# A change to a kernel

A Trainium2 kernel in raw Bass. Each change is traced through the code before it is run; then its result is given, and at the end why.

## The inputs

From the reference program:

~~~python
D_MODEL = 1024
BATCH = 1
SEQ = 512
DEPTH = 2
GRID_W = 64
CTX_LEN = 256
N_EVEN = (DEPTH + 1) // 2
N_ODD = DEPTH // 2
EPS = 1e-6
ML_HEADS = 4
ML_DK = 64
ML_DV = 128
ML_CHUNK = 64
SC_WIDTH = D_MODEL // 2
CONV_K = 3
HYB_SIZES = (ML_HEADS * ML_DK, ML_HEADS * ML_DK, ML_HEADS * ML_DV, ML_HEADS * ML_DV, 4 * ML_HEADS, SC_WIDTH, SC_WIDTH, SC_WIDTH)
HYB_IN = sum(HYB_SIZES)
HYB_OUT = ML_HEADS * ML_DV + SC_WIDTH
ATT_HEADS = 16
KV_HEADS = 4
HEAD_DIM = 64
ATT_IN = (ATT_HEADS + 2 * KV_HEADS) * HEAD_DIM
Q_BLOCK = 128
ROPE_THETA = 10000.0
MLP_HIDDEN = 4 * D_MODEL
DEPTH_2 = 1
CHUNK = 64
N_MEM = 256
SB_HEADS = 8
SB_HEAD_DIM = 64
SB_WIDTH = SB_HEADS * SB_HEAD_DIM
SB_BLOCK = 128
CONV_CH = 256
CONV_WIDTH = 31
SSM_CH = 256
SSM_GROUP = 16
SSM_GROUPS = SSM_CH // SSM_GROUP
SSM_STATE = 64
MIX_WIDTH = SB_WIDTH + CONV_CH + SSM_CH
IN_PROJ = 3 * SB_WIDTH + 2 * CONV_CH + SSM_CH
XA_HEADS = 4
XA_HEAD_DIM = D_MODEL // XA_HEADS
XA_WIDTH = XA_HEADS * XA_HEAD_DIM
def setup_inputs(seed=0):
    out = dict(first_inputs(seed))
    for name, value in second_inputs(seed + 1).items():
        if name != "x":
            out[name + "_2"] = value
    return out
def setup_inputs(seed=0):
    import zlib
    import numpy as np
    out = dict(_drawn_inputs(seed))
    spreads = {}
    factors = {'mlstm_norm_g': 6.261,
     'q_norm_g': 8.0,
     'k_norm_g': 8.0,
     'norm_mix_g_2': 6.666,
     'sb_q_norm_g_2': 8.0,
     'sb_k_norm_g_2': 8.0,
     'conv_dw_b_2': 7.826,
     'conv_ln_g_2': 8.0,
     'conv_ln_b_2': 8.0,
     'ssm_lam_re_2': 8.0,
     'ssm_lam_im_2': 3.111,
     'ssm_log_dt_2': 4.075,
     'ssm_b_re_2': 4.426,
     'ssm_b_im_2': 4.128,
     'ssm_c_re_2': 4.698,
     'ssm_c_im_2': 4.089,
     'branch_norm_g_2': 7.237,
     'norm_xa_g_2': 8.0,
     'norm_mem_g_2': 8.0,
     'xa_q_norm_g_2': 8.0,
     'xa_k_norm_g_2': 8.0,
     'norm_ffn_g_2': 8.0}
    for name, (base, spread) in spreads.items():
        noise = np.random.default_rng([zlib.crc32(name.encode()), seed]).standard_normal(out[name].shape)
        drawn = base * np.exp(spread * noise) if base else spread * noise
        out[name] = __import__('jax').numpy.asarray(drawn.astype(out[name].dtype))
    for name, factor in factors.items():
        out[name] = (out[name] * factor).astype(out[name].dtype)
    return out
~~~

## The kernel

This version passes the check below. Parts that the changes do not touch are left out, as marked.

~~~python
from contextlib import ExitStack
import numpy as np
import concourse.bass as bass
from concourse import mybir
F32 = mybir.dt.float32
F32R = mybir.dt.float32r
ALU = mybir.AluOpType
ACT = mybir.ActivationFunctionType
AX = mybir.AxisListType
P = 128
D = 1024
KC = D // P
NCTX = 256
NX = 512
NT = NCTX + NX
# ... lines 16 to 28 left out
TILE = KC * P
# ... lines 30 to 36 left out
C_ONE, C_ID, C_BLK, C_MF, C_MB, C_TRI, C_NEG, C_MS = range(8)
# ... lines 38 to 46 left out
PC = column_numbers([("ada_b", 96), ("n1g", 16), ("n2g", 16), ("conv_w", 12), ("mn_g", 4), ("gate_b", 4),
# ... lines 48 to 69 left out
def first(kind, nth=0):
# ... lines 71 to 80 left out
def block_program(nc, wstream, adastream, xin, mem, cvec, pcols, consts, ropes, ssm, small, out):
    stack = ExitStack()
    with stack:
        sems = {}
        def S(name):
            if name not in sems:
                sems[name] = stack.enter_context(nc.semaphore(name))
            return sems[name]
        base = nc.sbuf_base + (-nc.sbuf_base) % 64
        at = [base]
        def sb(name, shape, dt=F32, offset=None):
            size = 4 * int(np.prod(shape[1:]))
            if offset is None:
                offset = at[0]
                at[0] += size + (-size) % 32
            assert offset + size <= nc.sbuf_usable_end, (name, offset, size)
            return nc.alloc_sbuf_tensor_at(name, shape, dt, offset=offset)
        X = sb("X", [P, KC, NT])
# ... lines 99 to 110 left out
        MOD = sb("MOD", [P, 2, ADA_CHUNKS, 2])
# ... lines 112 to 114 left out
        AT = sb("AT", [P, KC, 2])
# ... lines 116 to 119 left out
        arena = at[0]
        HID = sb("HID", [P, HID_CHUNKS, 2, NT], F32R)
        T1 = sb("T1", [P, 2, NT])
        T2 = sb("T2", [P, 2, NT])
        ACC = sb("ACC", [P, NT])
        RS = sb("RS", [P, NT])
        SQ = T1
# ... lines 127 to 138 left out
        PS = nc.alloc_psum_tensor("PS", [P, 8, 512], F32)
        def const(i, rows=P, cols=P):
            return CST[0:rows, i, 0:cols]
        def pc(col, n=1, rows=P):
            return PCT[0:rows, col:col + n]
        def H(k):
            return (HA if k < 4 else HB)[:, k % 4]
        def bank(slot, r):
            return PS[:, 2 * slot, 0:NCTX] if r == "c" else PS[:, 2 * slot + 1, 0:NX]
# ... lines 148 to 153 left out
        def of_norm(n, step, value):
            order = ["0a", "0b", "1a", "1b", "2a", "2b", "2c"]
            if step in ("sq", "acc"):
                order.insert(3, "2m")
            elif step in ("scaled", "hi", "lo"):
                order.insert(4, "2m")
            def count(x):
                if step == "acc" and x not in ("0a", "2m"):
# ... lines 162 to 167 stand in the diff
            lo, hi = span(regions)
            return range(lo // P, hi // P)
        per = {"T": 16, "A": 8, "V": 8}
        freed_by = {"A": [0], "V": [0]}
        for _, who in PLAN:
            who = "V" if who == "W" else who
            for e in "AV":
                freed_by[e].append(freed_by[e][-1] + (e == who))
# ... lines 176 to 191 left out
        at_ = [arena + 71936]
# ... lines 193 to 206 left out
        REC = tiny("REC", [P, 2, ML_HEADS])
# ... lines 208 to 283 left out
        CH = sb("CH", [P, 2, NX + 32], offset=arena + 49152)
# ... lines 285 to 304 left out
        RSG = sb("RSG", [P, 3, NX], offset=arena + 61440)
        XQ = sb("XQ", [P, KC, NX], offset=arena + 16384)
        SQ3 = sb("SQ3", [P, 2, NX], offset=arena + 32768)
        HR3 = sb("HR3", [P, 2, NX], offset=arena + 36864)
        HT3 = sb("HT3", [P, 2, NX], offset=arena + 40960)
        XP = sb("XP", [P, 2, NCTX], offset=arena + 45056)
        XT = sb("XT", [P, 2, 2, NX], offset=arena + 49152)
        VB = sb("VB", [P, 2, NT], offset=arena + 61440)
        (R_DT, R_MAG, R_TH, R_COS, R_SIN, R_FR, R_FI, R_W0C, R_W7N, R_W7C, R_W7S, R_T0, R_T1, R_T2, R_T3, R_AR,
         R_AI, R_LR, R_M4) = range(19)
        def prm(i, c=None):
            return PRM[:, i, :] if c is None else PRM[:, i, c:c + 1]
        MIX_ORDER = [4, 5, 0, 1, 2, 3, 6, 7]
        MIX_GROUP = [0, 0, 1, 1, 1, 1, 2, 2]
        MIX_FIRST = [1, 0, 1, 0, 0, 0, 1, 0]
# ... lines 320 to 335 left out
        HEADS3 = Head("hq", [(1 + 2 * h, [(XQ[:, 2 * h + i, :], PC["xqg"] + i) for i in range(2)], NX, C_ONE, 256)
# ... lines 337 to 342 left out
        def sb_bank(a, i, lo, hi=NX):
# ... lines 344 to 369 left out
        def _(sp):
            def load(dst, src, name):
                sp.dma_start(dst, src).then_inc(S(name), 16)
# ... lines 373 to 447 left out
            sp.wait_ge(S("tile_done"), T_OUT2)
# ... lines 449 to 490 left out
            pool.wait_ge(S("tile_done"), 25)
# ... lines 492 to 593 left out
            pool.wait_ge(S("tile_done"), T_OUT2)
# ... lines 595 to 606 left out
        def _(pe):
            seen = {}
# ... lines 609 to 648 left out
                mm.then_inc(S("tile_done"), 1)
            def gemm_pair(t, regions, src, q=0, nk=KC, ready=None, order=None):
                pe.wait_ge(S("w_lo"), q * per["T"] + t + 2)
                banks_free(t, q)
                order = order or list(range(nk))
                for k in order:
                    ready(k)
                    a = src(k)
                    for tt in (t, t + 1):
                        if k == order[0] and tt > t:
                            banks_free(tt, q)
                        for wp, ap in ((0, 0), (0, 1), (1, 0)):
                            for bk, lo, hi in parts(tt % 2, regions):
                                mm = pe.matmul(PS[:, bk, 0:hi - lo], HL[:, tt % RING, wp, k * P:(k + 1) * P], a[:, ap, lo:hi],
                                               start=(k == order[0] and (wp, ap) == (0, 0)),
                                               stop=(k == order[-1] and (wp, ap) == (1, 0)))
                        if k == order[-1]:
                            mm.then_inc(S("tile_done"), 1)
            def gemm_wide(t0, n, width, blocks, banks, ready=None):
                banks_free(t0, 0, wide=True)
                per = TILE // width
                for j in range(n):
# ... lines 671 to 678 left out
                    mm.then_inc(S("tile_done"), 1)
# ... lines 680 to 685 left out
            def gemm_banks(t0, n, blocks, banks, other=0, between=None):
                width, per = 512, TILE // 512
# ... lines 688 to 691 left out
                for j in range(n):
# ... lines 693 to 708 left out
                    mm.then_inc(S("tile_done"), 1)
# ... lines 710 to 712 left out
            def norm_sum(n, regions, squares=None):
                squares = squares or regions
                blocks, last = blocks_of(regions), blocks_of(squares)
                pe.wait_ge(S("norm_acc"), of_norm(n, "acc", KC - (n != "0a")))
                for b in blocks:
                    mm = pe.matmul(PS[:, 5, b:b + 1], ACC[:, b * P:(b + 1) * P], const(C_ONE)[:, 0:1], start=(b == blocks[0]),
                              stop=True, skip_group_check=(b != blocks[0]))
                if n != "0a":
                    keep_clock(2 if len(blocks) > 4 else 1)
                    pe.wait_ge(S("norm_sq"), of_norm(n, "sq", KC))
                for b in last if n != "0a" else ():
                    mm = pe.matmul(PS[:, 5, b:b + 1], SQ[:, (KC - 1) % 2, b * P:(b + 1) * P], const(C_ONE)[:, 0:1],
                                   start=False, stop=True, skip_group_check=True)
                mm.then_inc(S("norm_sum"), 1)
            def norm_spread(n, regions):
                if n != "0a":
                    keep_clock(2)
                pe.wait_ge(S("norm_root"), of_norm(n, "root", 1))
                for b in blocks_of(regions):
                    bk, o = (5, b) if b < NCTX // P else (6, b - NCTX // P)
                    mm = pe.matmul(PS[:, bk, o * P:(o + 1) * P], RS[:, b:b + 1].to_broadcast([P, P]), const(C_ID),
                                   start=True, stop=True)
# ... lines 735 to 740 stand in the diff
                        pe.wait_ge(S("norm_lo"), of_norm(n, "lo", k + 1))
                        seen[n] = k + 1
                return ready
            def mlp(layer, t0, regions):
                nid = f"{layer}b"
                def quarter(q, t):
                    gemm_pair(t, regions, H, ready=lambda k: pe.wait_ge(S("norm_lo"), of_norm(nid, "lo", k + 1)))
                    for j in range(2, 8):
                        gemm(t + j, regions, H)
                    for j in range(8):
                        def ready(k):
                            if j == 0:
                                pe.wait_ge(S("hid_ready"), q * 8 + 32 * layer + k + 1)
# ... lines 754 to 759 left out
            def key_turns():
                pe.wait_ge(S("free_A"), freed_by["A"][4])
# ... lines 762 to 780 left out
            def mlstm():
# ... lines 782 to 809 left out
                def sums(n):
                    d, b = ML_STEPS[n]
                    pe.wait_ge(S("masked"), n + 1)
                    if n:
                        pe.wait_ge(S("num_read"), n)
                    if n >= 2:
                        pe.wait_ge(S("state_new"), states_until(n - 1))
                    for c in range(2):
                        dst = PS[:, 4 + c, 0:2 * (ML_DV + 1)]
                        if n >= 2:
                            pe.matmul(dst, QW[:, n % 2, c, :], STATE[d][:, c, :], start=True, stop=True)
                        for i in range(2):
                            o = slice(i * (ML_DV + 1), (i + 1) * (ML_DV + 1))
                            mm = pe.matmul(dst[:, o], DT[:, n % 2, 2 * c + i, :], V1[:, b, 2 * c + i, :], start=(n < 2),
                                           stop=True, skip_group_check=(n >= 2))
                    mm.then_inc(S("summed"), 1)
                    if WITH_STATE[n]:
                        pe.wait_ge(S("k_weighted"), states_until(n + 1))
                        if n:
                            pe.wait_ge(S("state_new"), states_until(n))
                        for c in range(2):
                            pair = slice(2 * c, 2 * c + 2)
                            mm = pe.matmul(PS[:, STATE_BANK[c], 0:2 * (ML_DV + 1)],
                                           KW[:, n % 2, pair, :].rearrange("p h n -> p (h n)"),
                                           V1[:, b, pair, :].rearrange("p h n -> p (h n)"), start=True, stop=True)
                        mm.then_inc(S("state_sums"), 1)
# ... lines 836 to 873 left out
            ready = norm_ready("0a")
# ... lines 875 to 889 left out
            ready = None
# ... lines 891 to 1008 left out
            ready = norm_ready("2a")
# ... lines 1010 to 1095 left out
            def logits(c):
# ... lines 1097 to 1103 left out
                for n, (a, i) in enumerate(SB_LOGITS):
# ... lines 1105 to 1109 left out
                    mm = pe.matmul(sb_bank(a, i, lo), KS[p, c, lo:lo + P], QS[p, c, lo:NX], start=(n < 6), stop=True,
                                   skip_group_check=True)
                    if n < 2:
                        mm.then_inc(S("sb_first"), 1)
                for a, i in SB_MASKS:
                    pe.matmul(sb_bank(a, i, i * P, (i + 1) * P), const(C_ID), const(C_MS), start=False, stop=True,
                              skip_group_check=True).then_inc(S("sb_logits"), 1)
# ... lines 1117 to 1180 left out
                    mix_sum(6)
                    mix_sum(7)
                pe.wait_ge(S("mix_lo"), MIX_ORDER.index(m) + 1)
            gemm_pair(t, "x", H, ready=mix_ready, order=MIX_ORDER)
# ... lines 1185 to 1193 stand in the diff
                elif 2 <= i < 8:
                    gemm(t + i, "x", H)
                for j, job in enumerate(HEADS3.jobs):
                    if job[0] == i - 1:
                        head_sums(HEADS3, j)
# ... lines 1199 to 1231 left out
                    xa_turn(n - 2)
                if n >= 6 and n % 4 == 2:
                    xa_values((n - 6) // 4)
            gemm_pair(t, "x", H, ready=lambda k: pe.wait_ge(S("xa_low"), k + 1))
# ... lines 1236 to 1245 stand in the diff
                    def ready(k):
                        if j == 0:
                            pe.wait_ge(S("hid_ready"), 64 + before + k + 1)
                    gemm(t + 2 * n + j, "x", lambda k: HID[:, k], nk=n, ready=ready)
# ... lines 1250 to 1252 left out
        def _(act):
            def high(t, q=0):
                if isinstance(q, int) and q * per["T"] + t >= LAST_TILE:
                    return
                act.wait_ge(S(f"w_in{t % RAW_RING}"), q * (per["T"] * 16 // RAW_RING) + 16 * (t // RAW_RING + 1))
                if t >= RING or not isinstance(q, int):
                    act.wait_ge(S("tile_done"), q * per["T"] + t - RING + 1)
                act.activation(HL[:, t % RING, 0, :], RAW[:, t % RAW_RING, :], ACT.Copy).then_inc(S("w_hi"), 1)
            def tile(t, q=0):
                high(t + AHEAD, q)
                act.wait_ge(S("tile_done"), q * per["T"] + t + 1)
            def evac(t, regions, dst, func=ACT.Copy, scale=1.0, sem="free_A"):
# ... lines 1265 to 1268 left out
            def square(n, k, lo, hi, sem, value):
                act.wait_ge(S(sem), value)
                if k >= 2:
                    act.wait_ge(S("norm_acc"), of_norm(n, "acc", k - 1))
                act.activation(SQ[:, k % 2, lo:hi], X[:, k, lo:hi], ACT.Square).then_inc(S("norm_sq"), 1)
# ... lines 1274 to 1277 left out
            def norm_root(n, regions):
                act.wait_ge(S("norm_sum"), of_norm(n, "sum", 1))
                blocks = blocks_of(regions)
                r = RS[:, blocks[0]:blocks[-1] + 1]
                rsqrt([(r, PS[:, 5, blocks[0]:blocks[-1] + 1])], D, "norm_rsqrt")
                act.wait_ge(S("norm_rsqrt"), of_norm(n, "rsqrt", 1))
                act.activation(r, r, ACT.Exp, scale=-0.5).then_inc(S("norm_rsqrt"), 1)
            def norm_high(n, k, regions, bias):
                act.wait_ge(S("norm_scaled"), of_norm(n, "scaled", k + 1))
                for r in regions:
                    lo, hi = REG[r]
                    b = bias(k, "xc".index(r)) if bias else None
                    f = dict(bias=b) if bias else {}
                    a = act.activation(H(k)[:, 0, lo:hi], norm_buffer(k)[:, lo:hi], ACT.Identity if bias else ACT.Copy, **f)
                a.then_inc(S("norm_hi"), 1)
            def norm(n, regions, bias, between=None):
                for k in range(KC):
# ... lines 1295 to 1300 stand in the diff
                        tile(t0 + j, q)
                        if j >= 2:
                            act.wait_ge(S("hid_ready"), q * 8 + 32 * layer + j - 1)
                        for bk, lo, hi in parts((t0 + j) % 2, regions):
                            a = act.activation(T1[:, j % 2, lo:hi], PS[:, bk, 0:hi - lo], ACT.Relu)
                        a.then_inc(S("free_A"), 1)
                        act.wait_ge(S("free_A"), q * 8 + freed_by["A"][t0 + j] + 1)
                        lo, hi = span(regions)
                        act.activation(HID[:, j, 0, lo:hi], T1[:, j % 2, lo:hi], ACT.Square).then_inc(S("hid_hi"), 1)
# ... lines 1310 to 1322 left out
            act.activation(prm(R_DT), pc(PC["ldt"], KC), ACT.Exp).then_inc(S("prm_act"), 1)
            act.wait_ge(S("prm_dve"), 1)
            act.activation(prm(R_MAG), prm(R_T0), ACT.Exp).then_inc(S("prm_act"), 1)
            act.wait_ge(S("prm_dve"), 2)
            act.activation(prm(R_SIN), prm(R_T1), ACT.Sin)
            act.activation(prm(R_T2), prm(R_T1), ACT.Sin, scale=0.5).then_inc(S("prm_act"), 1)
# ... lines 1329 to 1331 left out
            act.activation(CVE[:, :, :], CV[:, :, :], ACT.Exp, scale=-1.0).then_inc(S("c_exp"), 1)
# ... lines 1333 to 1335 left out
            act.activation(CB[:, :, :], PS[:, 0:4, :].rearrange("p (v b) n -> p v (b n)", v=2),
                           ACT.Copy).then_inc(S("c_rows_read"), 1)
            norm_root("0a", "cx")
            for g in range(3):
# ... lines 1340 to 1342 left out
                act.activation(ROW[:, g * P:(g + 1) * P], PS[:, ROW_BANK[g], 0:P], ACT.Copy).then_inc(S("act_once"), 1)
# ... lines 1344 to 1355 left out
            for i in range(4):
# ... lines 1357 to 1361 left out
                if i == 0:
                    act.wait_ge(S("gate_rows"), 1)
                    act.activation(RB[:, :], RB[:, :], ACT.Exp, scale=-1.0).then_inc(S("gate_exp"), 1)
# ... lines 1365 to 1375 left out
                            act.wait_ge(S("tile_done"), t)
# ... lines 1377 to 1422 left out
            def first_half(n):
                d, b = ML_STEPS[n]
                act.wait_ge(S("inverse"), n + 1)
                for h in range(ML_HEADS):
                    a = act.activation(HS[:, b, h, :], numerators()[:, h // 2, h % 2, 0:ML_DV], ACT.Copy,
                                       scale=REC[:, n % 2, h:h + 1])
# ... lines 1429 to 1449 left out
            act.wait_ge(S("tile_done"), 25)
# ... lines 1451 to 1511 left out
            def head_high(j):
                act.wait_ge(S("hn_ready"), j + 1)
                act.activation(HSPLIT[j][0], HJOBS[j][2], ACT.Copy).then_inc(S("hn_high"), 1)
            for i in range(1, SLOTS + 2):
                if i < SLOTS:
                    tile(t)
                    for j, (slot, r, dst, g, _) in enumerate(HJOBS):
                        if slot != i:
                            continue
                        src = bank(t % 2, r)
# ... lines 1522 to 1526 left out
                    act.wait_ge(S("hn_square"), sum(x[0] <= i for x in HJOBS))
                    act.sem_inc(S("free_A"), 1)
# ... lines 1529 to 1541 left out
            def att_exp(g):
# ... lines 1543 to 1546 left out
                act.activation(full, halves(PS[:, 4 + g % 2, :]), ACT.Exp, scale=HEAD_DIM ** -0.5).then_inc(S("att_exp"), 1)
                act.wait_ge(S("att_exp"), g + 1)
                act.activation(high, full, ACT.Copy).then_inc(S("att_ph"), 1)
            def att_high(c):
                act.wait_ge(S("att_out"), 2 * c + 2)
                act.activation(H(c)[:, 0, NCTX:NT], RC[:, :], ACT.Copy).then_inc(S("att_high"), 1)
# ... lines 1553 to 1562 left out
            for i in range(8):
                tile(t)
                square("1b", i, NCTX, NT, "x_new", of_norm("1a", "x_new", i + 1))
                t += 1
            norm_root("1b", "cx")
            norm("1b", "x", shift((1, 3)))
            mlp(1, t, "x", "2a")
            t += 64
            def head_evac(hd, t, s, reg="x"):
                j = max(i for i in range(len(hd.jobs)) if hd.first_square[i] <= s)
                _, parts, n, _, _ = hd.jobs[j]
                dst, g = parts[s - hd.first_square[j]]
                tile(t)
# ... lines 1576 to 1583 stand in the diff
                _, _, n, _, dim = hd.jobs[j]
                act.wait_ge(S(hd.name + "_sum"), j + 1)
                if j >= 2:
                    act.wait_ge(S(hd.name + "_scaled"), j - 1)
                rsqrt([(hd.hr[:, j % 2, 0:n], PS[:, 5 + 2 * (j % 2), 0:n])], dim, hd.name + "_rsqrt")
                act.wait_ge(S(hd.name + "_rsqrt"), (3 if hd is HEADS2 else 2) * j + 1)
                act.activation(hd.hr[:, j % 2, 0:n], hd.hr[:, j % 2, 0:n], ACT.Exp,
                               scale=-0.5).then_inc(S(hd.name + "_rsqrt"), 1)
                if hd is HEADS2:
                    act.wait_ge(S(hd.name + "_rsqrt"), 3 * j + 2)
                    act.activation(hd.ht[:, j % 2, 0:n], hd.hr[:, j % 2, 0:n], ACT.Square).then_inc(S(hd.name + "_rsqrt"), 1)
            norm_root("2a", "x")
            norm("2a", "x", None)
            for i in range(2):
                tile(t)
                act.activation(UU[:, i, :].rearrange("p (i j) -> p i j", i=4),
                               bank(t % 2, "x").rearrange("p (j i) -> p i j", i=4), ACT.Copy).then_inc(S("free_A"), 1)
                t += 1
            for i in range(2):
                tile(t)
                act.activation(HT2[:, i, :], bank(t % 2, "x"), ACT.Exp, scale=-1.0).then_inc(S("free_A"), 1)
# ... lines 1605 to 1608 left out
            for i in range(17):
# ... lines 1610 to 1613 left out
                else:
# ... lines 1615 to 1617 left out
                    for b in range(4):
                        if b < 3:
                            act.wait_ge(S("bank_done"), 6 + b)
                        else:
                            act.wait_ge(S("tile_done"), t)
# ... lines 1623 to 1639 left out
            act.activation(HT2[:, 0, :], HT2[:, 0, :], ACT.Exp, scale=-0.5).then_inc(S("cv_rsqrt"), 1)
# ... lines 1641 to 1651 left out
            for g in range(4):
                act.wait_ge(S("bt_done"), g + 1)
                act.activation(BT[:, g // 2, 4 * (g % 2):4 * (g % 2) + 4, :],
                               PS[:, 4 + g % 2, :].rearrange("p (c n) -> p c n", n=P), ACT.Copy).then_inc(S("bt_ready"), 1)
# ... lines 1656 to 1659 left out
            def sb_ln(c, a):
                act.wait_ge(S("sb_abs"), 2 * c + a + 1)
                act.activation(AB[:, a], AB[:, a], ACT.Exp, scale=-1.0).then_inc(S("sb_ln"), 1)
                act.wait_ge(S("sb_ln"), 4 * c + 2 * a + 1)
                act.activation(AB[:, a], AB[:, a], ACT.Ln, bias=1.0).then_inc(S("sb_ln"), 1)
            def sb_weights(c, a):
                for i in (3, 2, 1, 0):
                    act.wait_ge(S("sb_args"), 8 * c + 4 * a + 4 - i)
                    act.activation(WT[a][:, sb_part(i)], sb_bank(a, i, i * P), ACT.Exp).then_inc(S("sb_weights"), 1)
            def state_copy(g):
                act.wait_ge(S("y_done"), g + 1)
                act.activation(X[:, 2 * g:2 * g + 2, 0:NCTX], PS[:, 7, :].rearrange("p (a n) -> p a n", n=NCTX),
                               ACT.Copy).then_inc(S("y_out"), 1)
            act.wait_ge(S("hm_scaled"), len(HEADS2.jobs))
            act.wait_ge(S("cv_act"), 1)
            for c in range(SB_PAIRS):
                for n in range(6):
                    a = sb_abs(c, n)
                a.then_inc(S("sb_abs"), 1)
                sb_ln(c, 0)
                for n in range(6, 8):
                    a = sb_abs(c, n)
                a.then_inc(S("sb_abs"), 1)
# ... lines 1683 to 1695 stand in the diff
                if c < AHEAD:
                    high(t + c)
            def mix_square(k):
                if k == 0:
# ... lines 1700 to 1706 left out
                act.activation(SQM[:, k % 2, :], mix_source(k), ACT.Square).then_inc(S("mix_square"), 1)
            def mix_root(g):
# ... lines 1709 to 1712 left out
                act.activation(RSG[:, g, :], RSG[:, g, :], ACT.Exp, scale=-0.5).then_inc(S("mix_rsqrt"), 1)
                act.wait_ge(S("mix_rsqrt"), 3 * g + 2)
                act.activation(NTM[:, g, :], RSG[:, g, :], ACT.Square).then_inc(S("mix_rsqrt"), 1)
            def mix_high(k):
                act.wait_ge(S("mix_scaled"), k + 1)
                act.activation(H(MIX_ORDER[k])[:, 0, NCTX:NT], TB[:, k % 4, :], ACT.Copy).then_inc(S("mix_hi"), 1)
            def gate(c):
                act.wait_ge(S("clamped"), CLAMPS + c + 1)
                act.activation(GT[:, c, :], GT[:, c, :], ACT.Exp, scale=-1.0).then_inc(S("glu_exp"), 1)
# ... lines 1722 to 1724 left out
                act.activation(GR[:, c, :], GR[:, c, :], ACT.Exp, scale=-1.0).then_inc(S("glu_exp"), 1)
# ... lines 1726 to 1740 left out
            mix_high(5)
            mix_square(7)
            mix_root(2)
            mix_high(6)
# ... lines 1745 to 1754 stand in the diff
                    t += 1
                for j, job in enumerate(HEADS3.jobs[:-1]):
                    if job[0] == i - 1:
                        heads_rsqrt(HEADS3, j)
            def xa_turned(n):
# ... lines 1760 to 1763 left out
                act.activation(XT[:, h % 2, :, b * P:(b + 1) * P], PS[:, 2 + n % 2, 0:NCTX].rearrange("p (k q) -> p k q", k=2),
                               ACT.Copy).then_inc(S("xa_turned"), 1)
            def xa_high(h):
                act.wait_ge(S("xa_values"), h + 1)
                for dc in range(2):
                    act.activation(H(2 * h + dc)[:, 0, NCTX:NT], PS[:, 4 + 2 * (h % 2) + dc, :],
                                   ACT.Copy).then_inc(S("xa_high"), 1)
            for n in range(16 + 3):
                if n < 16:
# ... lines 1773 to 1775 left out
                    act.activation(XP[:, n % 2, :], PS[:, n % 2, 0:NCTX], ACT.Exp, scale=256 ** -0.5,
                                   bias=SM2[:, 1, n:n + 1], accum_out=SM2[:, 2, n:n + 1]).then_inc(S("xa_exp"), 1)
                if n == 1:
                    heads_rsqrt(HEADS3, 3)
                if 2 <= n < 18:
                    xa_turned(n - 2)
                if n >= 6 and n % 4 == 2:
# ... lines 1783 to 1792 stand in the diff
            x = slice(NCTX, NT)
            def group(t, q, n, before):
                for j in range(n):
# ... lines 1796 to 1804 stand in the diff
                for j in range(8):
                    tile(t + 2 * n + j, q)
            with act.Fori(0, 2) as q:
                group(t, q, 8, 0)
            group(t + 48, 0, 6, 16)
            per.update(T=16, A=8, V=8)
        @block.vector
        def _(dve):
# ... lines 1813 to 1831 left out
            def acc_square(n, k, lo, hi):
                dve.wait_ge(S("norm_sq"), of_norm(n, "sq", k + 1))
                if k == 0:
                    a = dve.tensor_copy(ACC[:, lo:hi], SQ[:, 0, lo:hi])
                else:
                    dve.wait_ge(S("norm_acc"), of_norm(n, "acc", k))
                    a = dve.tensor_tensor(ACC[:, lo:hi], ACC[:, lo:hi], SQ[:, k % 2, lo:hi], ALU.add)
                a.then_inc(S("norm_acc"), 1)
            def norm_root(n, regions):
                dve.wait_ge(S("norm_rsqrt"), of_norm(n, "rsqrt", 2))
                blocks = blocks_of(regions)
                b = slice(blocks[0], blocks[-1] + 1)
                r, t = RS[:, b], RS[:, 8 + blocks[0]:9 + blocks[-1]]
                link(dve.tensor_tensor(t, r, r, ALU.mult))
                link(dve.scalar_tensor_tensor(t, PS[:, 5, b], D * EPS, t, ALU.add, ALU.mult))
                dve.scalar_tensor_tensor(r, t, 3.0 * D, r, ALU.subtract, ALU.mult).then_inc(S("norm_root"), 1)
            def norm_scale(n, k, regions):
                if k >= 4:
                    dve.wait_ge(S("norm_lo"), of_norm(n, "lo", k - 3))
# ... lines 1851 to 1855 left out
                a.then_inc(S("norm_scaled"), 1)
            def norm_low(n, k, regions, bias):
                dve.wait_ge(S("norm_hi"), of_norm(n, "hi", k + 1))
                for r in regions:
                    lo, hi = REG[r]
                    high = H(k)[:, 0, lo:hi].bitcast(F32)
                    if bias:
                        a = dve.scalar_tensor_tensor(H(k)[:, 1, lo:hi], norm_buffer(k)[:, lo:hi], bias(k, "xc".index(r)),
                                                     high, ALU.add, ALU.subtract)
                    else:
                        a = dve.tensor_tensor(H(k)[:, 1, lo:hi], norm_buffer(k)[:, lo:hi], high, ALU.subtract)
                a.then_inc(S("norm_lo"), 1)
            def norm(n, regions, bias=None):
                dve.wait_ge(S("norm_sum"), of_norm(n, "sum", 2))
                for k in range(KC):
                    norm_scale(n, k, regions)
# ... lines 1872 to 1877 stand in the diff
                for bk, lo, hi in parts(t % 2, regions):
                    for r in regions:
                        p, q = max(lo, REG[r][0]), min(hi, REG[r][1])
                        if p >= q:
                            continue
                        c = "xc".index(r)
                        src = PS[:, bk, p - lo:q - lo]
                        if gate is None:
                            a = dve.tensor_tensor(X[:, m, p:q], src, X[:, m, p:q], ALU.add)
                        else:
                            a = dve.scalar_tensor_tensor(X[:, m, p:q], src, MOD[:, gate[0], gate[1] * KC + m, c:c + 1],
                                                         X[:, m, p:q], ALU.mult, ALU.add)
                return a
            def residual_tiles(t, regions, gate, stage, next_norm):
                lo, hi = span(regions)
                for m in range(KC):
                    if m:
                        acc_square(next_norm, m - 1, lo, hi)
                    dve.wait_ge(S("tile_done"), t + m + 1)
                    residual(t + m, m, regions, gate).then_inc(S("x_new"), 1)
                    dve.wait_ge(S("x_new"), of_norm(stage, "x_new", m + 1))
                    dve.sem_inc(S("free_V"), 1)
                    if next_norm == "0b" and m < 6:
                        ada(40 + m)
            def mlp(layer, t0, regions, next_norm):
                lo, hi = span(regions)
                free0 = freed_by["V"][t0]
                def quarter(q):
                    def low(j):
                        dve.wait_ge(S("hid_v"), q * 8 + 32 * layer + j + 1)
                        dve.wait_ge(S("hid_hi"), q * 8 + 32 * layer + j + 1)
                        dve.tensor_tensor(HID[:, j, 1, lo:hi], T2[:, j % 2, lo:hi],
                                          HID[:, j, 0, lo:hi].bitcast(F32), ALU.subtract).then_inc(S("hid_ready"), 1)
                    for j in range(8):
                        dve.wait_ge(S("free_A"), q * 8 + freed_by["A"][t0 + j] + 1)
# ... lines 1913 to 1923 left out
                    for m in range(8):
# ... lines 1925 to 1927 left out
                        dve.wait_ge(S("tile_done"), q * 16 + t0 + 8 + m + 1)
# ... lines 1929 to 1940 left out
                            dve.sem_inc(S("x_new"), 1)
# ... lines 1942 to 1944 left out
            def ada(i, q=0, stride=0):
# ... lines 1946 to 1952 left out
                for v in range(2):
                    col = 2 * i + v
# ... lines 1955 to 1960 left out
            def modulation(layer, lo, hi):
                n = hi - lo
                b = pc(PC["ada_b"] + layer * ADA_CHUNKS + lo, n).unsqueeze(2).to_broadcast([P, n, 2])
                src = MOD[:, layer, lo:hi, :]
                if (layer, lo) == (0, 0):
                    dve.wait_ge(S("ada_pe_done"), COLUMNS_DONE)
                    src = PS[:, 4, 0:2 * n].rearrange("p (n c) -> p n c", c=2)
# ... lines 1968 to 1978 left out
                    dve.wait_ge(S("tile_done"), tiles)
            def plain_gains(c, col):
                link(dve.tensor_scalar(AT[:, :, c], pc(col, KC), -0.5 / D, None, ALU.mult))
# ... lines 1982 to 1997 left out
            src = prm(R_TH)
            for x in part:
                link(dve.scalar_tensor_tensor(prm(R_T1), prm(R_T3), -float(x), src, ALU.mult, ALU.add))
                src = prm(R_T1)
# ... lines 2002 to 2053 left out
            dve.wait_ge(S("tile_done"), 5)
# ... lines 2055 to 2084 left out
            def blocks(x):
# ... lines 2086 to 2103 left out
                dve.wait_ge(S("tile_done"), t + 2)
# ... lines 2105 to 2198 left out
            dve.wait_ge(S("tile_done"), 25)
# ... lines 2200 to 2234 left out
            dve.wait_ge(S("tile_done"), t + 2)
# ... lines 2236 to 2285 left out
            def att_max(n, b):
                u = 4 * n + b
                dve.wait_ge(S("att_rows"), u + 1)
                at_ = 2 * ((5 * n + b) % 2)
                src = PS[:, at_:at_ + 2, :].rearrange("p b n -> p (b n)")[:, 0:NT]
# ... lines 2291 to 2341 left out
            def heads_scale(hd, j):
                _, parts, n, _, dim = hd.jobs[j]
                r, total, sq = hd.hr[:, j % 2, 0:n], PS[:, 5 + 2 * (j % 2), 0:n], hd.ht[:, j % 2, 0:n]
                if hd is HEADS2:
                    dve.wait_ge(S(hd.name + "_rsqrt"), 3 * j + 3)
                else:
                    dve.wait_ge(S(hd.name + "_rsqrt"), 2 * j + 2)
                    link(dve.tensor_tensor(sq, r, r, ALU.mult))
                link(dve.scalar_tensor_tensor(total, total, dim * EPS, sq, ALU.add, ALU.mult))
                link(dve.scalar_tensor_tensor(total, total, 3.0 * dim, r, ALU.subtract, ALU.mult))
                for dst, _ in parts:
                    a = refined(dst, dst, total, dim)
                a.then_inc(S(hd.name + "_scaled"), 1)
# ... lines 2355 to 2367 left out
                dve.wait_ge(S("tile_done"), t + 2 * i + 4)
# ... lines 2369 to 2374 left out
            def taps(n):
                for k in range(tap[0], min(tap[0] + n, CONV_W)):
                    for c in range(2):
                        w = pc(PC["dww"] + c * CONV_W + k)
                        src = CH[:, c, k:k + NX]
# ... lines 2380 to 2434 left out
            def turn_in(u):
                dve.wait_ge(S("bu_done"), u + 1)
                o = slice(u % 2 * 2 * P, u % 2 * 2 * P + 2 * P)
                sums = PS[:, 7, :].rearrange("p (b n) -> p b n", b=2)
# ... lines 2439 to 2508 left out
            def mix_low(k):
                m = MIX_ORDER[k]
                dve.wait_ge(S("mix_hi"), k + 1)
                dve.tensor_tensor(H(m)[:, 1, NCTX:NT], TB[:, k % 4, :], H(m)[:, 0, NCTX:NT].bitcast(F32),
                                  ALU.subtract).then_inc(S("mix_lo"), 1)
# ... lines 2514 to 2542 left out
            mix_low(5)
            dve.wait_ge(S("glu_out"), 2)
            mix_root(2)
            mix_scale(6)
# ... lines 2547 to 2559 stand in the diff
                if part == 0:
                    dve.wait_ge(S("hq_rsqrt"), 8)
                    link(dve.tensor_tensor(sq, r, r, ALU.mult))
                elif part == 1:
                    link(dve.scalar_tensor_tensor(sq, total, 256 * EPS, sq, ALU.add, ALU.mult))
                elif part == 2:
                    link(dve.scalar_tensor_tensor(r, sq, 3.0 * 256, r, ALU.subtract, ALU.mult))
# ... lines 2567 to 2580 left out
            def xa_low(h):
                for dc in range(2):
                    k = 2 * h + dc
                    dve.wait_ge(S("xa_high"), k + 1)
                    dve.tensor_tensor(H(k)[:, 1, NCTX:NT], PS[:, 4 + 2 * (h % 2) + dc, :],
                                      H(k)[:, 0, NCTX:NT].bitcast(F32), ALU.subtract).then_inc(S("xa_low"), 1)
            for n in range(16 + 3):
                if n < 16:
                    xa_bias(n)
                if 1 <= n < 17:
                    xa_probs(n - 1)
                if 2 <= n < 7:
# ... lines 2593 to 2603 stand in the diff
                def low(j):
                    dve.wait_ge(S("hid_hi"), q * 8 + 64 + before + j + 1)
                    dve.tensor_tensor(HID[:, j, 1, x], VB[:, j % 2, x], HID[:, j, 0, x].bitcast(F32),
# ... lines 2607 to 2619 stand in the diff
                    dve.tensor_tensor(VB[:, j % 2, x], bank((t + 2 * j + 1) % 2, "x"), T1[:, j % 2, x],
                                      ALU.mult).then_inc(S("ffn_mid"), 1)
                    dve.wait_ge(S("ffn_mid"), at_ + 1)
                    dve.sem_inc(S("free_V"), 1)
                    if j:
                        low(j - 1)
                low(n - 1)
                for m in range(8):
                    dve.wait_ge(S("tile_done"), q * per["T"] + t + 2 * n + m + 1)
                    residual(t + 2 * n + m, m, "x", None).then_inc(S("free_V"), 1)
                    dve.wait_ge(S("free_V"), q * per["V"] + freed_by["V"][t + 2 * n + m + 1])
                    if before:
                        dve.sem_inc(S("x_new"), 1)
# ... lines 2633 to 2735 left out
def rope_tables():
# ... lines 2737 to 2741 left out
    col = (d // half) * 16 + d % 16
# ... lines 2743 to 2772 left out
~~~

## The check

Each version is built for the chip and then run in the instruction-level simulator with its race detector on. The run must end, and the outputs must be finite and agree with the reference within bounds. A version can fail by a data race, a semaphore race, a deadlock, NaN or inf, wrong values, a read of memory that it has not written, or a refusal by the build. The simulator fills memory that was never written with NaN and refuses most reads of bytes that still belong to an earlier tile.

## Change 1, to the kernel above

~~~diff
--- before.py
+++ after.py
@@ -162,6 +162,7 @@
                     return KC - 1
                 return {"sum": 2, "rsqrt": 2, "root": 1}.get(step, KC)
             return sum(count(x) for x in order[:order.index(n)]) + value
+        GAINS = {"2b": of_norm("2b", "scaled", 1), "2c": of_norm("2b", "scaled", 3 + KC)}
         def norm_buffer(k):
             return (T1 if k % 4 < 2 else T2)[:, k % 2]
         def blocks_of(regions):
@@ -735,6 +736,30 @@
                 mm.then_inc(S("norm_sum"), 1)
                 if n != "0a":
                     keep_clock(6 if n in ("0b", "1a") else 4)
+            def late_norm(n, regions):
+                blocks = blocks_of(regions)
+                def sums(src, first):
+                    for b in blocks:
+                        mm = pe.matmul(PS[:, 5, b:b + 1], src(b), const(C_ONE)[:, 0:1], start=(first and b == blocks[0]),
+                                       stop=True, skip_group_check=not (first and b == blocks[0]))
+                    return mm
+                pe.wait_ge(S("norm_acc"), of_norm(n, "acc", KC - 1))
+                sums(lambda b: ACC[:, b * P:(b + 1) * P], True)
+                def ready(k):
+                    if seen.get(n, 0) > k:
+                        return
+                    if k == 1:
+                        pe.wait_ge(S("norm_sq"), of_norm(n, "sq", KC))
+                        sums(lambda b: SQ[:, (KC - 1) % 2, b * P:(b + 1) * P], False).then_inc(S("norm_sum"), 1)
+                    if k == 4:
+                        pe.wait_ge(S("norm_root"), of_norm(n, "root", 1))
+                        for b in blocks:
+                            mm = pe.matmul(PS[:, 6, b * P - NCTX:(b + 1) * P - NCTX], RS[:, b:b + 1].to_broadcast([P, P]),
+                                           const(C_ID), start=True, stop=True)
+                        mm.then_inc(S("norm_sum"), 1)
+                    pe.wait_ge(S("norm_lo"), of_norm(n, "lo", k + 1))
+                    seen[n] = k + 1
+                return ready
             def norm_ready(n):
                 def ready(k):
                     if seen.get(n, 0) <= k:
@@ -1185,9 +1210,7 @@
             for j in range(2, 8):
                 gemm(t + j, "x", H)
             t += 8
-            norm_sum("2b", "x")
-            norm_spread("2b", "x")
-            ready = norm_ready("2b")
+            ready = late_norm("2b", "x")
             for i in range(9):
                 if i == 0:
                     gemm_pair(t, "x", H, ready=ready)
@@ -1236,10 +1259,9 @@
             for j in range(2, 8):
                 gemm(t + j, "x", H)
             t += 8
-            norm_sum("2c", "x")
-            norm_spread("2c", "x")
+            ready2c = late_norm("2c", "x")
             def group(t, n, before):
-                gemm_pair(t, "x", H, ready=lambda k: pe.wait_ge(S("norm_lo"), of_norm("2c", "lo", k + 1)))
+                gemm_pair(t, "x", H, ready=ready2c)
                 for j in range(2, 2 * n):
                     gemm(t + j, "x", H)
                 for j in range(8):
@@ -1295,6 +1317,20 @@
                     if k == 3 and between:
                         between()
                     norm_high(n, k, regions, bias)
+            def late_high(n, stage, k):
+                act.wait_ge(S("x_new"), of_norm(stage, "x_new", k + 1))
+                act.activation(H(k)[:, 0, NCTX:NT], X[:, k, NCTX:NT], ACT.Copy,
+                               scale=AT[:, k, 0:1]).then_inc(S("norm_hi"), 1)
+            def late_norm(n, stage):
+                act.wait_ge(S("norm_scaled"), GAINS[n])
+                late_high(n, stage, 0)
+                late_high(n, stage, 1)
+                square(n, KC - 1, NCTX, NT, "x_new", of_norm(stage, "x_new", KC))
+                late_high(n, stage, 2)
+                late_high(n, stage, 3)
+                norm_root(n, "x")
+                for k in range(4, KC):
+                    late_high(n, stage, k)
             def mlp(layer, t0, regions, next_norm):
                 def quarter(q):
                     for j in range(8):
@@ -1576,8 +1612,12 @@
                 if s >= 2:
                     jj = max(i for i in range(len(hd.jobs)) if hd.first_square[i] <= s - 2)
                     act.wait_ge(S(hd.name + "_sum"), jj + 1)
-                act.activation(dst, bank(t % 2, reg), ACT.Copy, scale=pc(g))
-                act.activation(hd.sq[:, s % 2, 0:n], bank(t % 2, reg), ACT.Square).then_inc(S(hd.name + "_square"), 1)
+                src = bank(t % 2, reg)
+                if hd is HEADS3:
+                    act.wait_ge(S("norm_scaled"), GAINS["2b"] + 2 + s)
+                    src = T1[:, s % 2, NCTX:NT]
+                act.activation(dst, src, ACT.Copy, scale=pc(g))
+                act.activation(hd.sq[:, s % 2, 0:n], src, ACT.Square).then_inc(S(hd.name + "_square"), 1)
                 act.wait_ge(S(hd.name + "_square"), s + 1)
                 act.sem_inc(S("free_A"), 1)
             def heads_rsqrt(hd, j):
@@ -1683,13 +1723,13 @@
                 sb_ln(c, 1)
                 if c:
                     act.wait_ge(S("sb_summed"), c)
+                if c == 3:
+                    state_copy(1)
                 sb_weights(c, 0)
                 if c == 1:
                     act.wait_ge(S("pe_once"), PE_ONCE["lag_sums"])
                     act.activation(KER[:, :, :], PS[:, 7, 0:2 * P].rearrange("p (g n) -> p g n", n=P),
                                    ACT.Copy).then_inc(S("act_once"), 1)
-                if c == 3:
-                    state_copy(1)
                 sb_weights(c, 1)
                 if c == 2:
                     state_copy(0)
@@ -1745,10 +1785,10 @@
             mix_high(7)
             for i in range(8):
                 tile(t)
-                square("2b", i, NCTX, NT, "x_new", of_norm("2a", "x_new", i + 1))
+                if i < KC - 1:
+                    square("2b", i, NCTX, NT, "x_new", of_norm("2a", "x_new", i + 1))
                 t += 1
-            norm_root("2b", "x")
-            norm("2b", "x", None)
+            late_norm("2b", "2a")
             for i in range(9):
                 if i < 8:
                     head_evac(HEADS3, t, i)
@@ -1783,10 +1823,10 @@
                     xa_high((n - 6) // 4)
             for i in range(8):
                 tile(t)
-                square("2c", i, NCTX, NT, "x_new", of_norm("2b", "x_new", i + 1))
+                if i < KC - 1:
+                    square("2c", i, NCTX, NT, "x_new", of_norm("2b", "x_new", i + 1))
                 t += 1
-            norm_root("2c", "x")
-            norm("2c", "x", None)
+            late_norm("2c", "2b")
             act.wait_ge(S("norm_lo"), of_norm("2c", "lo", KC))
             act.wait_ge(S("norm_hi"), of_norm("2c", "hi", KC))
             per.update(T=24, A=8, V=16)
@@ -1796,9 +1836,8 @@
                     tile(t + 2 * j, q)
                     if j >= 2:
                         act.wait_ge(S("ffn_mid"), q * 8 + before + j - 1)
-                    src = bank((t + 2 * j) % 2, "x")
-                    act.activation(T2[:, j % 2, x], src, ACT.Copy)
-                    act.activation(T1[:, j % 2, x], src, ACT.Exp, scale=-1.0).then_inc(S("free_A"), 1)
+                    act.wait_ge(S("free_A"), q * per["A"] + freed_by["A"][t + 2 * j + 1])
+                    act.activation(T1[:, j % 2, x], T2[:, j % 2, x], ACT.Exp, scale=-1.0).then_inc(S("ffn_step"), 1)
                     tile(t + 2 * j + 1, q)
                     act.wait_ge(S("ffn_mid"), q * 8 + before + j + 1)
                     act.activation(HID[:, j, 0, x], VB[:, j % 2, x], ACT.Copy).then_inc(S("hid_hi"), 1)
@@ -1872,6 +1911,22 @@
                     if k:
                         norm_low(n, k - 1, regions, bias)
                 norm_low(n, KC - 1, regions, bias)
+            def late_low(n, k):
+                dve.wait_ge(S("norm_hi"), of_norm(n, "hi", k + 1))
+                dve.scalar_tensor_tensor(H(k)[:, 1, NCTX:NT], X[:, k, NCTX:NT], AT[:, k, 0:1],
+                                         H(k)[:, 0, NCTX:NT].bitcast(F32), ALU.mult, ALU.subtract).then_inc(S("norm_lo"), 1)
+            def late_norm(n):
+                for k in range(4):
+                    late_low(n, k)
+                norm_root(n, "x")
+                for k in range(4, KC):
+                    late_low(n, k)
+                dve.wait_ge(S("norm_sum"), of_norm(n, "sum", 2))
+                dve.tensor_copy(SQ[:, 0, NCTX:NT], PS[:, 6, :]).then_inc(S("norm_scaled"), 1)
+                dve.wait_ge(S("norm_scaled"), GAINS[n] + 1)
+            def late_gains(n, col):
+                plain_gains(0, col)
+                dve.sem_inc(S("norm_scaled"), 1)
             def shift(layer):
                 return lambda k, c: MOD[:, layer[0], layer[1] * KC + k, c:c + 1]
             def residual(t, m, regions, gate):
@@ -2547,13 +2602,18 @@
             mix_scale(7)
             mix_low(6)
             mix_low(7)
+            late_gains("2b", PC["xag"])
             residual_tiles(t, "x", None, "2a", "2b")
             t += 8
-            plain_gains(0, PC["xag"])
-            norm_root("2b", "x")
-            norm("2b", "x")
-            for j in range(3):
-                heads_scale(HEADS3, j)
+            late_norm("2b")
+            for i in range(KC):
+                if i >= 2:
+                    dve.wait_ge(S("free_A"), freed_by["A"][t + i - 1])
+                dve.wait_ge(S("tile_done"), t + i + 1)
+                dve.tensor_tensor(T1[:, i % 2, NCTX:NT], SQ[:, 0, NCTX:NT], bank((t + i) % 2, "x"),
+                                  ALU.mult).then_inc(S("norm_scaled"), 1)
+                if i in (2, 4, 6):
+                    heads_scale(HEADS3, i // 2 - 1)
             t += 8
             def last_head(part):
                 r, total, sq = HR3[:, 1, :], PS[:, 7, :], HT3[:, 0, :]
@@ -2593,11 +2653,10 @@
                     last_head(n - 2)
                 if n >= 6 and n % 4 == 2:
                     xa_low((n - 6) // 4)
+            late_gains("2c", PC["ffng"])
             residual_tiles(t, "x", None, "2b", "2c")
             t += 8
-            plain_gains(0, PC["ffng"])
-            norm_root("2c", "x")
-            norm("2c", "x")
+            late_norm("2c")
             per.update(T=24, A=8, V=16)
             x = slice(NCTX, NT)
             def group(t, q, n, before):
@@ -2607,13 +2666,18 @@
                                       ALU.subtract).then_inc(S("hid_ready"), 1)
                 for j in range(n):
                     at_ = q * 8 + before + j
-                    dve.wait_ge(S("free_A"), q * per["A"] + freed_by["A"][t + 2 * j + 1])
+                    dve.wait_ge(S("tile_done"), q * per["T"] + t + 2 * j + 1)
+                    dve.tensor_tensor(T2[:, j % 2, x], SQ[:, 0, NCTX:NT], bank((t + 2 * j) % 2, "x"),
+                                      ALU.mult).then_inc(S("free_A"), 1)
+                    dve.wait_ge(S("ffn_step"), at_ * 5 + 1)
                     dve.tensor_scalar(T1[:, j % 2, x], T1[:, j % 2, x], 1.0, None, ALU.add).then_inc(S("ffn_step"), 1)
-                    dve.wait_ge(S("ffn_step"), at_ * 3 + 1)
+                    dve.wait_ge(S("ffn_step"), at_ * 5 + 2)
                     dve.reciprocal(T1[:, j % 2, x], T1[:, j % 2, x]).then_inc(S("ffn_step"), 1)
-                    dve.wait_ge(S("ffn_step"), at_ * 3 + 2)
+                    dve.wait_ge(S("ffn_step"), at_ * 5 + 3)
                     dve.tensor_tensor(T1[:, j % 2, x], T1[:, j % 2, x], T2[:, j % 2, x], ALU.mult).then_inc(S("ffn_step"), 1)
-                    dve.wait_ge(S("ffn_step"), at_ * 3 + 3)
+                    dve.wait_ge(S("ffn_step"), at_ * 5 + 4)
+                    dve.tensor_tensor(T1[:, j % 2, x], SQ[:, 0, NCTX:NT], T1[:, j % 2, x], ALU.mult).then_inc(S("ffn_step"), 1)
+                    dve.wait_ge(S("ffn_step"), at_ * 5 + 5)
                     dve.wait_ge(S("tile_done"), q * per["T"] + t + 2 * j + 2)
                     if j >= 2:
                         dve.wait_ge(S("hid_ready"), 64 + at_ - 1)
~~~

### Trace

1. Hunks in diff order.
- `GAINS`: two `norm_scaled` values.
- PE `late_norm`: sums into bank 5 at k=0/1 and a spread into bank 6 at k=4, `norm_sum` +2. It replaces `norm_sum`/`norm_spread` for 2b and 2c.
- ACT `late_high`/`late_norm`: H high = X*AT, `norm_hi`; square 7 moves inside.
- `head_evac`: HEADS3 source becomes `T1[:, s % 2, NCTX:NT]`.
- `state_copy(1)` moves before `sb_weights(3, 0)`.
- ACT residual loops lose square 7; the FFN exp now reads T2 and increments `ffn_step`.
- DVE `late_low`, `late_norm`, `late_gains`; the root row is kept in `SQ[:, 0, NCTX:NT]`.
- DVE HEADS3 loop multiplies banks into T1. The FFN group adds two multiplies by `SQ[:, 0]` and uses five `ffn_step` per j.

2. `norm_scaled` counts. Let B be `of_norm("2b","scaled",0)`. `GAINS["2b"]` = B+1. `late_gains` raises to B+1, the bank 6 copy to B+2, and the eight head multiplies to B+3..B+10. `head_evac` waits `GAINS["2b"] + 2 + s` = B+3+s, matching multiply s. `GAINS["2c"]` = B+11, met by the second `late_gains`, and the copy makes B+12. The counts are consistent.

3. Squares. `residual_tiles` accumulates k=0..6, so `norm_acc` reaches 7 = KC-1 for the norm. ACT `square(n, 7)` waits acc 6, which covers the k=5 read of `SQ[:, 1]`, and then writes `SQ[:, 1]`. PE waits acc 7, sums ACC, and at k=1 waits sq 8 before adding `SQ[:, 1]`. `norm_sum` 1 and 2 follow at k=1 and k=4. Values agree.

4. Does the interleaving lock? PE k=1 needs square 7, which ACT issues after highs 0 and 1. ACT `norm_root` needs `norm_sum` 1, which needs only `norm_lo` 1 before it. DVE does lows 0..3, then root. PE at k=4 waits root after lo 4, and ACT highs 4..7 follow its own root. No cycle appears here.

5. Does PE repeat the 2c sums in a loop? PE `group(t, n, before)` takes no q and waits `64 + before + k + 1`, so its visible waits carry no loop variable. With unrolled calls `seen["2c"]` is 8 after the first, and the later calls return early. The calling lines are left out.

6. AT and H. `late_gains("2b")` precedes the x_new increments, and ACT waits `GAINS` before reading AT. For 2c the DVE rewrites AT after `late_low` waited on all eight `norm_hi`, so ACT's reads are over. H(k) is rewritten by ACT after `tile(t)` for all eight projection tiles, so PE's reads are done. `scale=AT[:, k, 0:1]` is a legal per-partition operand on ACT.

7. Where does the root row live? The DVE runs `dve.tensor_copy(SQ[:, 0, NCTX:NT], PS[:, 6, :])`, and the allocation says `SQ = T1`. So the row occupies `T1[:, 0, 256:768]`. The copy itself is followed by `wait_ge(S("norm_scaled"), GAINS[n] + 1)`, so its first reader is ordered.

8. HEADS3 loop by hand. i=0: wait `tile_done` t+1, then `tensor_tensor(T1[:, 0, NCTX:NT], SQ[:, 0, NCTX:NT], bank)`. Output and first input are the same bytes, so the root row is replaced by root*tile0, with `norm_scaled` B+3. i=1: the `if i >= 2` wait is skipped, and the only wait is `tile_done` t+2. The instruction reads `SQ[:, 0]`, that is `T1[:, 0]`, the output of i=0.

9. Does anything order i=1's read after i=0's write? Nothing on the DVE waits B+3. `tile_done` t+2 comes from PE: the pair t, t+1 is finished with `norm_lo`, `norm_sum` and bank waits for tiles t-2 and t-1, none of which comes from the head multiply. The Trainium skill's page on VectorE says the drain between two DVE instructions does not make a same-engine read-after-write safe. The code agrees with this: `acc_square` waits `norm_acc` before rereading ACC, and the copy of step 7 has its own wait. The i=0 write and i=1 read are therefore an unordered pair on every schedule.

10. Later trips. i=2 waits `free_A` `freed_by["A"][t + 1]`, meaning ACT finished head 0, which had itself waited for B+3. That orders i=2 behind i=0. i=2 then writes `T1[:, 0]` again; before `heads_scale(HEADS3, 0)` nothing waits for this write. `heads_scale` does wait on `hq_rsqrt` 2 and contains `link` calls, whose definition is left out. It may order i=3. i=1 remains unprotected whatever those do. i=7 would read a product of tiles, not the root.

11. Values. Even with order, head 1 gets root*tile0*tile1 instead of root*tile1. The head normalisation divides out a per-column scale, but tile0 differs per partition, so q is wrong.

12. FFN group. j=0: `T2[:, 0]` = SQ*bank, `free_A`; ACT waits that and writes exp into `T1[:, 0]`, destroying the root row in `SQ[:, 0]`. The exp, +1, reciprocal, and multiply steps take `ffn_step` 1..4, then `T1[:, 0] = SQ[:, 0] * T1[:, 0]` squares one value instead of scaling it. Ordering: each step waits at_*5+1..+5, five increments each. ACT's next T1 write waits the `free_A` that DVE posts after these, so no race appears here, only wrong numbers.

13. PSUM. Bank 6 is copied after `norm_sum` 2, and bank 5 root reads precede lo 4. HEADS3 sums in banks 5 and 7 need head squares, which need the DVE multiplies issued later, so bank 5 is clear. The HEADS3 GEMM x tiles use banks 1 and 3, read by DVE alone, and freed by ACT's `free_A` after `norm_scaled`.

14. `state_copy(1)` now waits `y_done` 2 before the weights of c=3, a=0. Whether PE issues that y sum before needing those weights stands in lines left out, so it stays open.

15. Weighing. The alias `SQ = T1` puts the kept root row in the slot that the head loop and FFN overwrite. Met first is the i=1 read of `T1[:, 0]` just after the i=0 write with no wait between them, certain on every schedule and reportable before any output is compared. Wrong values would follow if the race were not reported. The forecast is a data race on the VectorE queue, with wrong values as the alternative.

Verdict before the run: it fails with a data race (chance of passing: 3 in 100).

### Result

The version failed with a data race.

~~~text
RaceCondition: Single-core race (core 0)
READ(T1_66) without proper synchronization with prior op WRITE(T1_66) which is DVE instruction #1586, but this READ is only synchronized with DVE instructions through #1585.
Prior Instruction I-20841 : DVE TensorTensor wait:S[tile_done]>=224 out=[dt.float32@T1_66_set+256:[[1536, 128], [1, 512]]] in=[dt.float32@T1_66_set+256:[[1536, 128], [1, 512]], dt.float32@PS_set+1536:[[4096, 128], [1, 512]]] op=AluOpType.mult  update:S[norm_scaled]++1
Current Instruction I-20843 : DVE TensorTensor wait:S[tile_done]>=225 out=[dt.float32@T1_66_set+1024:[[1536, 128], [1, 512]]] in=[dt.float32@T1_66_set+256:[[1536, 128], [1, 512]], dt.float32@PS_set+512:[[4096, 128], [1, 512]]] op=AluOpType.mult  update:S[norm_scaled]++1
~~~

## Trying a fix

Step 9 found it. I-20841 is the multiply i=0 (`tile_done` 224, DVE #1586), and I-20843 is i=1 (225), synchronized only through #1585. Both read `T1_66_set+256`, the aliased root row; step 12 found the FFN twin. The row needs bytes outside those writes.

~~~diff
--- before.py
+++ after.py
@@ -164,4 +164,7 @@
             return sum(count(x) for x in order[:order.index(n)]) + value
         GAINS = {"2b": of_norm("2b", "scaled", 1), "2c": of_norm("2b", "scaled", 3 + KC)}
+        ROOT_ROW = T1[:, :, 0:NCTX]
+        def root_view(a):
+            return a.rearrange("p (a n) -> p a n", n=NCTX)
         def norm_buffer(k):
             return (T1 if k % 4 < 2 else T2)[:, k % 2]
@@ -1923,5 +1926,5 @@
                     late_low(n, k)
                 dve.wait_ge(S("norm_sum"), of_norm(n, "sum", 2))
-                dve.tensor_copy(SQ[:, 0, NCTX:NT], PS[:, 6, :]).then_inc(S("norm_scaled"), 1)
+                dve.tensor_copy(ROOT_ROW, root_view(PS[:, 6, :])).then_inc(S("norm_scaled"), 1)
                 dve.wait_ge(S("norm_scaled"), GAINS[n] + 1)
             def late_gains(n, col):
@@ -2611,5 +2614,5 @@
                     dve.wait_ge(S("free_A"), freed_by["A"][t + i - 1])
                 dve.wait_ge(S("tile_done"), t + i + 1)
-                dve.tensor_tensor(T1[:, i % 2, NCTX:NT], SQ[:, 0, NCTX:NT], bank((t + i) % 2, "x"),
+                dve.tensor_tensor(root_view(T1[:, i % 2, NCTX:NT]), ROOT_ROW, root_view(bank((t + i) % 2, "x")),
                                   ALU.mult).then_inc(S("norm_scaled"), 1)
                 if i in (2, 4, 6):
@@ -2668,5 +2671,5 @@
                     at_ = q * 8 + before + j
                     dve.wait_ge(S("tile_done"), q * per["T"] + t + 2 * j + 1)
-                    dve.tensor_tensor(T2[:, j % 2, x], SQ[:, 0, NCTX:NT], bank((t + 2 * j) % 2, "x"),
+                    dve.tensor_tensor(root_view(T2[:, j % 2, x]), ROOT_ROW, root_view(bank((t + 2 * j) % 2, "x")),
                                       ALU.mult).then_inc(S("free_A"), 1)
                     dve.wait_ge(S("ffn_step"), at_ * 5 + 1)
@@ -2677,5 +2680,6 @@
                     dve.tensor_tensor(T1[:, j % 2, x], T1[:, j % 2, x], T2[:, j % 2, x], ALU.mult).then_inc(S("ffn_step"), 1)
                     dve.wait_ge(S("ffn_step"), at_ * 5 + 4)
-                    dve.tensor_tensor(T1[:, j % 2, x], SQ[:, 0, NCTX:NT], T1[:, j % 2, x], ALU.mult).then_inc(S("ffn_step"), 1)
+                    dve.tensor_tensor(root_view(T1[:, j % 2, x]), ROOT_ROW, root_view(T1[:, j % 2, x]),
+                                      ALU.mult).then_inc(S("ffn_step"), 1)
                     dve.wait_ge(S("ffn_step"), at_ * 5 + 5)
                     dve.wait_ge(S("tile_done"), q * per["T"] + t + 2 * j + 2)
~~~

The 512 root values now fill columns 0:256 of both `T1` rows, while head and FFN writes touch only 256:768. Counts and space are unchanged. `XT` overlays these bytes between the two norms, but ACT first waits for the last head multiply, and the 2c copy follows its readers. A checker treating the two-run pattern as one span would still object at i=1. Left-out lines and an unseen second fault also weigh against it. Chance of passing: 72 in 100.

The patched version passed the check.

The run passed, and the pass was not repeated on a chip. The patch cures the fault: no head or FFN write reaches the kept row, so i=1 no longer reads what i=0 wrote. It adds no wait and gives up no part of the change. The single-span risk named in the forecast did not appear. The two FFN edits mend the overwrite of step 12, but no run tested them alone.

## Why change 1 failed

The rule rests on the Trainium skill's VectorE page, by which the drain between two VectorE instructions does not make a read after a write safe: such a pair needs a wait or an explicit drain. The second rule is that a kept value needs bytes that no write reaches before its last reader. A wait alone would still have left a destroyed row.

Before the change no such row was kept: HEADS3 read its banks on ACT, and in the FFN ACT copied the bank of each tile `t + 2 * j` into `T2`, so `T1` was free for scratch.

A chip would be harmed too. That page measured stale tails between consecutive VectorE operations, and even in perfect order tile 1 would be multiplied by tile 0 as well (not run).

The trace in hindsight. The forecast before the first run was right, and steps 7 to 9 decided it: the alias, the in-place write at i=0 and the unguarded read at i=1.

Four details are false, without effect on the verdict. Step 1 puts the first sums into bank 5 at k=0, but PE issues the sums of `ACC` when `late_norm` is called, before `gemm_pair` starts. Step 4 says that `norm_sum` 1 "needs only `norm_lo` 1 before it", but PE also waits `norm_acc` and `norm_sq`. Step 9 lists `norm_sum` among PE's waits, but PE increments it, and its `ready` waits on `norm_sq`, `norm_root` and `norm_lo`. Steps 10 and 11 number tiles as heads, but each job of `HEADS3` takes two tiles (`2 * h + i`), so i=1 is the second tile of head 0.

The wrong values of steps 11 and 12 were never run with the order mended.

Step 5 left the calls of PE's `group` open, step 9's bank waits and step 10's `link` rest on left-out bodies, and step 14 left the moved `state_copy(1)` open. The patched version keeps that move and the PE code, so in the simulator the doubts about calls and deadlock close. The chip is not settled by that.

To carry over. When a change keeps a value in a buffer for longer, resolve the buffer's aliases and run the first two trips of the loop that reads it, checking whether a write lands on those bytes and which semaphore orders the next read, even on one VectorE queue.
